# A change to a kernel

A Trainium2 kernel in raw Bass. Each change is traced through the code before it is run; then its result is given, and at the end why.

## The inputs

From the reference program:

~~~python
D_MODEL = 1024
BATCH = 1
SEQ = 128
DEPTH = 2
DEC_BATCH = 1
DEC_SEQ = 256
PAST_LEN = 128
GRID_W = 64
ROPE_BASE = 10000.0
EPS = 1e-6
Q_BLOCK = 128
N_ATTN = (DEPTH + 1) // 2
N_SSD = DEPTH // 2
A_HEADS = 4
A_DQK = 64
A_DV = 2 * A_DQK
A_QK_W = A_HEADS * 2 * A_DQK
A_V_W = A_HEADS * A_DV
B_HEADS = 4
B_NOPE = 128
B_ROPE = 64
B_DQK = B_NOPE + B_ROPE
B_DV = 128
B_Q_LORA = 384
B_KV_LORA = 256
ATTN_SPLITS = (A_QK_W, 2 * A_QK_W, 2 * A_QK_W + A_V_W, 2 * A_QK_W + A_V_W + B_Q_LORA,
               2 * A_QK_W + A_V_W + B_Q_LORA + B_KV_LORA)
ATTN_IN = 2 * A_QK_W + A_V_W + B_Q_LORA + B_KV_LORA + B_ROPE
ATTN_OUT = A_HEADS * A_DV + B_HEADS * B_DV
SSD_DI = 2 * D_MODEL
SSD_P = 64
SSD_H = SSD_DI // SSD_P
SSD_N = 128
SSD_G = 4
SSD_CONV = 3
SSD_CHUNK = 128
SSD_CONV_DIM = SSD_DI + 2 * SSD_G * SSD_N
SSD_IN = SSD_DI + SSD_CONV_DIM + 2 * SSD_H
SSD_SPLITS = (SSD_DI, SSD_DI + SSD_CONV_DIM)
XBC_SPLITS = (SSD_DI, SSD_DI + SSD_G * SSD_N)
N_EXPERTS = 16
TOP_K = 2
~~~

The reference program's inputs, by name, type and shape:

~~~text
x_prompt: float32 [1, 128, 1024]
x_sample: float32 [1, 256, 1024]
cache_a_k: float32 [1, 1, 128, 4, 2, 64]
cache_a_v: float32 [1, 1, 128, 4, 128]
cache_b_ckv: float32 [1, 1, 128, 256]
cache_b_krope: float32 [1, 1, 128, 64]
state_ssd: float32 [1, 1, 2, 32, 64, 128]
c: float32 [1, 1024]
c_ctx: float32 [1024]
mod_w: float32 [2, 1024, 6144]
mod_b: float32 [2, 6144]
norm1_g: float32 [2, 1024]
norm2_g: float32 [2, 1024]
attn_w_in: float32 [1, 1024, 2240]
a_qk_g: float32 [1, 2, 64]
a_lambda: float32 [1, 4, 64]
a_sub_g: float32 [1, 128]
b_qa_g: float32 [1, 384]
b_wq_up: float32 [1, 384, 768]
b_kva_g: float32 [1, 256]
b_wkv_up: float32 [1, 256, 1024]
b_qk_g: float32 [1, 2, 192]
attn_w_out: float32 [1, 1024, 1024]
ssd_w_in: float32 [1, 1024, 5184]
ssd_conv_w: float32 [1, 3, 3072]
ssd_conv_b: float32 [1, 3072]
ssd_dt_bias: float32 [1, 2, 32]
ssd_a_log: float32 [1, 2, 32]
ssd_d: float32 [1, 32]
ssd_norm_g: float32 [1, 2048]
ssd_w_out: float32 [1, 2048, 1024]
router_w: float32 [1024, 16]
router_bias: float32 [16]
moe_w_in: float32 [2, 16, 1024, 512]
moe_w_out: float32 [2, 16, 256, 1024]
shared_w_in: float32 [2, 1024, 512]
shared_w_out: float32 [2, 256, 1024]
~~~

## The kernel

This version passes the check below. Parts that the changes do not touch are left out, as marked.

~~~python
from contextlib import ExitStack
import numpy as np
import concourse.bass as bass
from concourse import mybir
F32 = mybir.dt.float32
F32R = mybir.dt.float32r
ALU = mybir.AluOpType
ACT = mybir.ActivationFunctionType
AX = mybir.AxisListType
P = 128
D = 1024
KC = D // P
# ... lines 13 to 15 left out
TILES = NTOK // P
# ... lines 17 to 28 left out
PAST = slice(128, 256)
# ... lines 30 to 33 left out
SSD_G = 4
XCH = 16
PIECE = 2048
RAW = 3
SPL = 3
JOB_BANKS = 6
# ... lines 40 to 45 stand in the diff
MOD_GROUPS = PIECE // 512
MOD_W = 2 * PIECE // P
D_EXP = 256
PER_GRP = NEXP // NGRP
# ... lines 50 to 54 left out
def expert_order():
    def up(i):
        return [f"u{i}_{part}" for part in range(UP_PARTS)]
    def down(i):
        return [f"d{i}_{part}" for part in range(DOWN_PARTS)]
# ... lines 60 to 66 left out
_VEC = [("c", 16), ("norm_g", 64), ("gq_a", 1), ("gk_a", 1), ("sub_g", 1), ("bqa_g", 3), ("bkva_g", 2),
        ("gq_bn", 1), ("gq_br", 1), ("gk_bn", 1), ("gk_br", 1), ("rbias", 16),
        ("conv_w", 72), ("conv_b", 24), ("ssd_d", 16), ("ssd_g", 16), ("dt_bias", 64), ("a_log", 64),
        ("router", 128)]
_KONST = [("ident", 128), ("ones", 128), ("eps", 1), ("one", 1), ("rank16", 16), ("rank4", 4)]
# ... lines 72 to 101 left out
def plan_jobs():
# ... lines 103 to 106 left out
    for u in range(len(UNITS) + 2):
        if u < len(UNITS):
            names += [f"S{u}_0", f"S{u}_1"] if UNITS[u][0] == "A" else [f"S{u}_0"]
        if turned_at(u) is not None:
            names.append(f"turn{turned_at(u)}")
        if u >= 2:
            names.append(f"W{u - 2}")
        if 0 <= u - SUM_AT < HEADS:
            names.append(f"N_o{u - SUM_AT}")
# ... lines 116 to 136 left out
    for hg in range(2 * SSD_G):
# ... lines 138 to 151 left out
JOB, BANK_OF = plan_jobs()
# ... lines 153 to 193 left out
def build(nc, inp, out):
    ctx = ExitStack()
    with ctx:
# ... lines 197 to 200 left out
            def put(self, name, shape, dt=F32):
                t = nc.alloc_sbuf_tensor_at(name, [P] + shape, dt, offset=self.at)
                self.at += (int(np.prod(shape)) * 4 + 31) // 32 * 32
                assert self.at <= self.end, (name, self.at)
                return t
# ... lines 206 to 288 left out
        xf = mz.put("xf", [XCH, NTOK])
# ... lines 290 to 292 left out
        bc = mz.put("bc", [8, NTOK])
        kssd = mz.put("kssd", [KSSD_W])
        dts_at = mz.at
        dts = mz.put("dts", [8, TILES * 64])
# ... lines 297 to 301 left out
        mk = Map(mz.at)
        s0 = mk.put("s0", [2, 512])
        s1a = mk.put("s1a", [512])
        s1b = nc.alloc_sbuf_tensor_at("s1b", [P, 512], F32, offset=dts_at + TILES * 64 * 4)
# ... lines 306 to 319 stand in the diff
        squares = [sq, sq, msq, ysq]
        bank = [ctx.enter_context(nc.psum_tensor(f"bank{i}", [P, 512], F32)) for i in range(8)]
        acs_dram = nc.dram_tensor("acs_rows", [64, NTOK], F32).ap()
        def sem(name):
            return ctx.enter_context(nc.semaphore(name))
        raw_in = [sem(f"raw_in{i}") for i in range(RAW)]
        hi_done, lo_done, mod_used = sem("hi_done"), sem("lo_done"), sem("mod_used")
        jobs_done = sem("jobs_done")
        bank_taken = [sem(f"bank_taken{i}") for i in range(JOB_BANKS)]
        tables_in, x_in, katt_in, cache_in, kssd_in = (
            sem("tables_in"), sem("x_in"), sem("katt_in"), sem("cache_in"), sem("kssd_in"))
        silc_zero, silc_ready = sem("silc_zero"), sem("silc_ready")
        modrow_ready, mod_turned, mod_ready = sem("modrow_ready"), sem("mod_turned"), sem("mod_ready")
        cos_done = sem("cos_done")
        rstd_ready, xr_ready = sem("rstd_ready"), sem("xr_ready")
        sq_ready, sq_used, h32_ready, hhi_ready, hlo_ready = (
            sem("sq_ready"), sem("sq_used"), sem("h32_ready"), sem("hhi_ready"), sem("hlo_ready"))
        dve_step = sem("dve_step")
        lam_in, lam_prod, lam_exp = sem("lam_in"), sem("lam_prod"), sem("lam_exp")
        asq_ready, rms_ready, roped = sem("asq_ready"), sem("rms_ready"), sem("roped")
        nmax_ready, w_ready = sem("nmax_ready"), sem("w_ready")
        o_done, o_taken, osq_ready, o_normed, ohi_ready, olo_ready = (
            sem("o_done"), sem("o_taken"), sem("osq_ready"), sem("o_normed"), sem("ohi_ready"), sem("olo_ready"))
        rhi_ready, rlo_ready, member_ready, groups_ready, place_ready, kmoe_in = (
            sem("rhi_ready"), sem("rlo_ready"), sem("member_ready"), sem("groups_ready"), sem("place_ready"),
            sem("kmoe_in"))
        hid_hi_ready, hid_lo_ready = sem("hid_hi_ready"), sem("hid_lo_ready")
        class LoopSems:
            def __init__(self, layer):
                def own(name):
                    return sem(f"{name}_{layer}")
# ... lines 351 to 362 left out
        y_zeroed = sem("y_zeroed")
        def block_count(eng):
            return eng.value_load(blk_grp[0:1, BLOCK_COLS:BLOCK_COLS + 1], min_val=MIN_BLOCKS, max_val=MAX_BLOCKS)
        def last_block(eng):
            return eng.value_load(blk_grp[0:1, BLOCK_COLS + 1:BLOCK_COLS + 2], min_val=MIN_BLOCKS - 1,
# ... lines 368 to 381 stand in the diff
        def v(name, i=0, n=None):
            a, b = VEC[name]
            return vec[:, a + i:(a + i + n if n else b)]
        def k(name, i=0, n=None):
            a, b = KONST[name]
            return kon[:, a + i:(a + i + n if n else b)]
# ... lines 388 to 396 left out
        def finished(eng, job):
            eng.wait_ge(jobs_done, job + 1)
        def taken(eng, job):
            b, before = BANK_OF[job]
            eng.wait_ge(bank_taken[b], before + 1)
# ... lines 402 to 408 left out
        def bk(job):
            return bank[BANK_OF[job][0]]
# ... lines 411 to 416 left out
        def _(sp):
# ... lines 418 to 427 left out
            def moe(layer):
# ... lines 429 to 431 left out
                for slot in range(SLOTS):
                    sp.sem_inc(ls.e_lo[slot], 1)
# ... lines 434 to 453 left out
        def _(pool):
            def low_part(q):
                pool.wait_ge(hi_done, q + 1)
                pos = AT[SPLITS[q]]
                pool.tensor_tensor(wlo[:, q % SPL, :], raw[:, pos % RAW, :], whi[:, q % SPL, :].bitcast(F32),
                                   ALU.subtract).then_inc(lo_done, 1)
            def moe(layer):
# ... lines 461 to 465 left out
                with pool.Fori(0, block_count(pool)) as it:
                    for j in range(GRP_UNITS):
                        if by_pool(j):
                            pool.wait_ge(ls.e_hi, it * GRP_UNITS + (j + 1))
                            pool.tensor_tensor(unit(wlo, j), unit(raw, j), unit(whi, j).bitcast(F32),
                                               ALU.subtract).then_inc(ls.e_lo[j % SLOTS], 1)
            nlow = [0]
            def low_to(name):
                while nlow[0] <= SPLIT_NO[name]:
                    low_part(nlow[0])
                    nlow[0] += 1
# ... lines 477 to 482 left out
            low_to("bqc2kr")
            scaled_x(0)
            low_to("va_hi")
            cos2 = ka("cos").unsqueeze(1).to_broadcast([P, 2, NLAT])
            pool.wait_ge(katt_in, 16)
            for i, tgt in enumerate(rope_targets(q_a, k_a, q_br, k_br)):
                finished(pool, JOB[f"rope{i}"])
                pool.tensor_tensor(tgt, tgt, cos2, ALU.mult).then_inc(cos_done, 1)
            low_to("sb0")
            scaled_x(1)
            low_to("sd0")
            moe(0)
# ... lines 495 to 525 stand in the diff
                                   ALU.subtract).then_inc(ylo_ready, 1)
            low_to("sb1")
            scaled_x(3)
            low_to("sd1")
            moe(1)
        @block.scalar
        def _(act):
# ... lines 533 to 550 left out
            def norm(phase, x_jobs):
# ... lines 552 to 559 left out
                took(act.activation(rstd[:, :], bk(n)[:, 0:NTOK], ACT.Sqrt, bias=k("eps"), scale=1.0 / D), n)
# ... lines 561 to 580 left out
            act.activation(lam[:, 2:4], lam[:, 0:2], ACT.Exp).then_inc(lam_exp, 1)
# ... lines 582 to 590 left out
            def b(job, w=NTOK):
                return bk(JOB[job])[:, 0:w]
# ... lines 593 to 652 left out
            for u in range(len(UNITS) + 2):
                if u < len(UNITS):
# ... lines 655 to 659 left out
                    for i in range(2 if kind == "A" else 1):
                        job = JOB[f"S{u}_{i}"]
                        took(act.activation(e_sb[:, u % 2, i, 0:nk], bk(job)[:, 0:nk], ACT.Exp,
                                            bias=stat[:, u % 2, i:i + 1], scale=1.0,
# ... lines 664 to 676 left out
                if 0 <= u - ROOT_AT < HEADS:
# ... lines 678 to 684 left out
                    took(act.activation(ars[:, i % 3, 0:NTOK], bk(n)[:, 0:NTOK], ACT.Sqrt, bias=k("eps"),
                                        scale=1.0 / P), n)
# ... lines 687 to 698 left out
            def moe(layer, x_jobs):
# ... lines 700 to 750 left out
                def result_hi(it):
                    act.wait_ge(ls.e_used[(GRP_UNITS - 1) % SLOTS], it * SLOT_USES + (1 + SLOT_USES))
                    for half in range(2):
                        act.copy(yhi_e[:, bass.ds(it, 1), half * 512:(half + 1) * 512],
                                 bank[Y_BANK + half][:, :].unsqueeze(1)).then_inc(ls.y_hi_ready, 1)
# ... lines 756 to 788 left out
                for slot in range(SLOTS):
                    act.sem_inc(ls.e_used[slot], 1)
# ... lines 791 to 812 left out
            took(act.copy(acsT[0:64, :], bk(n)[0:64, 0:NTOK]), n)
            act.activation(dts[:, 7, 0:64], v("a_log"), ACT.Exp).then_inc(dt_exp, 1)
            def conv_in(job, i):
# ... lines 816 to 818 left out
                act.copy(cv[:, i % 2, 1:1 + NPROMPT], bk(job)[:, 0:NPROMPT])
                took(act.copy(cv[:, i % 2, 2 + NPROMPT:2 + NTOK], bk(job)[:, NPROMPT:NTOK]), job)
            def conv_silu(i, dst, c):
                act.wait_ge(conv_ready, i + 1)
                bias = v("conv_b", c, 1)
                act.activation(dst[:, 0:NPROMPT], ct[:, i % 2, 0:NPROMPT], ACT.Silu, bias=bias)
                act.activation(dst[:, NPROMPT:NTOK], ct[:, i % 2, NPROMPT + 1:NTOK + 1], ACT.Silu,
                               bias=bias).then_inc(conv_out, 1)
            act.wait_ge(pads_ready, 1)
            chunk = [(JOB[f"bc{i}"], bc[:, i, :], XCH + i) for i in range(8)]
            chunk += [(JOB[f"xs{i}"], xf[:, i, :], i) for i in range(XCH)]
# ... lines 830 to 835 left out
            act.activation(dts[:, 2, :], dts[:, 1, :], ACT.Exp, scale=-1.0).then_inc(dt_exp, 1)
            act.wait_ge(dt_biased, 2)
            act.activation(dts[:, 5, :], dts[:, 3, :], ACT.Ln).then_inc(dt_ln, 1)
# ... lines 839 to 847 left out
            act.activation(dts[:, 6, :], bk(n)[:, 192:384], ACT.Exp)
            took(act.copy(dts[:, 5, :], bk(n)[:, 0:192]), n)
            n = JOB["cs1"]
            finished(act, n)
            took(act.activation(dts[:, 3, :], bk(n)[:, 0:192], ACT.Exp), n)
            conv_step(4)
            conv_step(5)
            split_to("xsw0")
            n = JOB["csT"]
            finished(act, n)
# ... lines 858 to 863 stand in the diff
                split_to(f"xsw{i + 1}" if i < 7 else "zw0")
                conv_step(8 + 2 * i)
                conv_step(9 + 2 * i)
            conv_step(24)
            for i in range(8):
                split_to(f"zw{i + 1}" if i < 7 else "sow0")
                for c in (2 * i, 2 * i + 1):
                    n = JOB[f"z{c}"]
                    finished(act, n)
                    took(act.activation(z[:, c, :], bk(n)[:, 0:NTOK], ACT.Silu), n)
# ... lines 874 to 886 stand in the diff
                    act.wait_ge(s0_decayed, 2 * (hg - 1))
                act.dma_start(s0[:, hg % 2, :].rearrange("p (r c) -> p r c", r=2),
                              inp["s0T"][:, :, hg * 256:(hg + 1) * 256]).then_inc(s0_in[hg % 2], 16)
            act.wait_ge(acs_out, 16)
# ... lines 891 to 893 left out
            fetch_rows(1)
            def turned_out(hg):
                if hg % 2 == 0:
                    n = JOB[f"bt{hg // 2}"]
# ... lines 898 to 926 stand in the diff
                        out_of(f"st{hg}_0", (pf[:, :], bk(JOB[f"st{hg}_0"])[:, 0:512]))
                        taken(act, JOB[f"st{hg}_0"])
                        for dr in range(2):
                            act.dma_start(out["new_s"][:, dr, hg * 256:(hg + 1) * 256],
                                          pf[:, dr * 256:(dr + 1) * 256]).then_inc(pf_out, 16)
                    if t == 1 and hg + 1 < 2 * SSD_G:
                        turned_out(hg + 1)
                        fetch_state(hg + 1)
            act.wait_ge(y_ready, 2 * SSD_G * TILES)
            def group_squares(g):
                for c in range(4 * g, 4 * g + 4):
# ... lines 938 to 941 left out
                    act.activation(ysq[:, c % 2, :], xf[:, c, :], ACT.Square).then_inc(ysq_ready, 1)
            group_squares(0)
            for g in range(SSD_G):
# ... lines 945 to 948 left out
                took(act.activation(yrs[:, g % 2, :], bk(n)[:, 0:NTOK], ACT.Sqrt, bias=k("eps"), scale=1.0 / 512), n)
                if g + 1 < SSD_G:
                    group_squares(g + 1)
                for c in range(4 * g, 4 * g + 4):
                    act.wait_ge(yn_ready, c + 1)
                    act.copy(yhi[:, c, :], xf[:, c, :]).then_inc(yhi_ready, 1)
            for i in range(3, KC):
                split_to(f"sow{i}")
            split_to("sa1")
            act.wait_ge(pf_out, 32 * 2 * SSD_G)
            moe(1, JOB["so0"])
        @block.vector
        def _(dve):
# ... lines 962 to 967 left out
            def add_mod(layer, s):
                in_core = (layer, s) in CORE_SETS
                job = JOB[f"turn{CORE_SETS.index((layer, s))}"] if in_core else None
                from_bank = bk(job) if in_core else bank[TURN_BANK]
# ... lines 972 to 980 left out
            def gains(phase):
                layer, which = divmod(phase, 2)
# ... lines 983 to 991 left out
            def norm(phase):
                layer, which = divmod(phase, 2)
                for kc in range(KC + 1):
                    if kc < KC:
# ... lines 996 to 998 left out
                        for cls, (a, e) in enumerate(CLASSES):
# ... lines 1000 to 1003 left out
                    if kc >= 1:
                        dve.wait_ge(hhi_ready, KC * phase + kc)
                        dve.tensor_tensor(hlo[:, kc - 1, :], normed(phase, kc - 1), hhi[:, kc - 1, :].bitcast(F32),
                                          ALU.subtract).then_inc(hlo_ready, 1)
# ... lines 1008 to 1119 left out
            def out_lo(h):
                dve.wait_ge(ohi_ready, h + 1)
                dve.tensor_tensor(hlo[:, h, :], o_sb[:, h, :], hhi[:, h, :].bitcast(F32), ALU.subtract).then_inc(
# ... lines 1123 to 1125 left out
            for u in range(len(UNITS) + 1):
# ... lines 1127 to 1137 left out
                if u >= 1:
# ... lines 1139 to 1142 left out
                    st = stat[:, w % 2, :]
# ... lines 1144 to 1149 left out
                    if kind == "A":
# ... lines 1151 to 1155 left out
                        dve.scalar_tensor_tensor(w_sb[:, w % 2, 0:nk], e_sb[:, w % 2, 0, 0:nk], st[:, 4:5],
                                                 e_sb[:, w % 2, 1, 0:nk], ALU.mult, ALU.subtract).then_inc(w_ready, 1)
# ... lines 1158 to 1275 left out
            def moe(layer):
# ... lines 1277 to 1279 left out
                dve.tensor_tensor(rlo[:, :, :], v("router").rearrange("p (k e) -> p k e", e=NEXP),
                                  rhi[:, :, :].bitcast(F32), ALU.subtract).then_inc(rlo_ready, 1)
# ... lines 1282 to 1289 left out
                for c in range(2):
                    dve.wait_ge(hid_hi_ready, 2 * layer + c + 1)
                    dve.tensor_tensor(hidlo[:, c, :], p2[:, c, :], hidhi[:, c, :].bitcast(F32),
                                      ALU.subtract).then_inc(hid_lo_ready, 1)
# ... lines 1294 to 1305 left out
                def low_e(it, j):
                    if not by_pool(j):
                        dve.wait_ge(ls.e_hi, it * GRP_UNITS + (j + 1))
                        dve.tensor_tensor(unit(wlo, j), unit(raw, j), unit(whi, j).bitcast(F32),
                                          ALU.subtract).then_inc(ls.e_lo[j % SLOTS], 1)
# ... lines 1311 to 1315 left out
                def turned_lo(it, i):
                    dve.wait_ge(ls.ht_hi_ready, it * PER_GRP + (i + 1))
                    dve.tensor_tensor(ht_lo[:, i % 2, :, :], bank[T_BANK + i % 2][:, 0:2 * P].rearrange(
                        "p (c t) -> p c t", c=2), ht_hi[:, i % 2, :, :].bitcast(F32), ALU.subtract).then_inc(
                        ls.ht_lo_ready, 1)
                def result_lo(it):
                    for half in range(2):
                        part = (slice(None), bass.ds(it, 1), slice(half * 512, (half + 1) * 512))
                        dve.wait_ge(ls.y_hi_ready, it * 2 + (half + 1))
                        dve.tensor_tensor(ylo_e[part], bank[Y_BANK + half][:, :].unsqueeze(1), yhi_e[part].bitcast(F32),
                                          ALU.subtract).then_inc(ls.y_lo_ready, 1)
                def one_block(it, last):
                    dve.tensor_copy(gate_now[:, :].unsqueeze(1), gates[:, bass.ds(it, 1), :]).then_inc(ls.gate_ready, 1)
# ... lines 1329 to 1371 left out
                for kc in range(KC):
                    residual(JOB[f"comb{layer}_{kc}"], layer, 5, kc)
# ... lines 1374 to 1389 left out
            took(dve.tensor_tensor(dts[:, 0, :].rearrange("p (t d) -> p t d", t=TILES),
                                   bk(n)[:, 0:192].rearrange("p (t d) -> p t d", t=TILES),
                                   v("dt_bias").unsqueeze(1).to_broadcast([P, TILES, 64]), ALU.add), n)
            taken(dve, n)
            dve.scalar_tensor_tensor(dts[:, 1, :], dts[:, 0, :], -1.0, dts[:, 0, :], ALU.mult, ALU.max).then_inc(
                dt_biased, 1)
            dve.wait_ge(dt_exp, 2)
            dve.tensor_scalar(dts[:, 3, :], dts[:, 2, :], 1.0, None, ALU.add).then_inc(dt_biased, 1)
            dve.wait_ge(dt_biased, 2)
            step(dve.tensor_scalar(dts[:, 4, :], dts[:, 3, :], -1.0, None, ALU.add))
            settle()
            step(dve.tensor_scalar(dts[:, 1, :], dts[:, 4, :], 0.0, None, ALU.is_equal))
            settle()
            step(dve.tensor_tensor(dts[:, 4, :], dts[:, 4, :], dts[:, 1, :], ALU.add))
            settle()
            step(dve.reciprocal(dts[:, 4, :], dts[:, 4, :]))
            dve.wait_ge(dt_ln, 1)
            step(dve.tensor_tensor(dts[:, 5, :], dts[:, 5, :], dts[:, 1, :], ALU.add))
            settle()
            step(dve.tensor_tensor(dts[:, 5, :], dts[:, 5, :], dts[:, 4, :], ALU.mult))
            settle()
            step(dve.tensor_tensor(dts[:, 5, :], dts[:, 5, :], dts[:, 2, :], ALU.mult))
            settle()
            step(dve.scalar_tensor_tensor(dts[:, 0, :], dts[:, 0, :], 0.0, dts[:, 5, :], ALU.max, ALU.add))
            settle()
            step(dve.tensor_scalar(dts[:, 7, 0:64], dts[:, 7, 0:64], -1.0, None, ALU.mult))
            settle()
            dve.tensor_tensor(dts[:, 1, :].rearrange("p (t d) -> p t d", t=TILES),
                              dts[:, 0, :].rearrange("p (t d) -> p t d", t=TILES),
                              dts[:, 7, 0:64].unsqueeze(1).to_broadcast([P, TILES, 64]), ALU.mult).then_inc(dt_ready, 1)
            def conv(i):
                job, c = (JOB[f"bc{i}"], XCH + i) if i < 8 else (JOB[f"xs{i - 8}"], i - 8)
                taken(dve, job)
                if i >= 2:
                    dve.wait_ge(conv_out, i - 1)
                w = NTOK + 1
                t = ct[:, i % 2, 0:w]
                step(dve.tensor_scalar(t, cv[:, i % 2, 0:w], v("conv_w", c, 1), None, ALU.mult))
                settle()
                step(dve.scalar_tensor_tensor(t, cv[:, i % 2, 1:1 + w], v("conv_w", 24 + c, 1), t, ALU.mult, ALU.add))
                settle()
                dve.scalar_tensor_tensor(t, cv[:, i % 2, 2:2 + w], v("conv_w", 48 + c, 1), t, ALU.mult,
                                         ALU.add).then_inc(conv_ready, 1)
            for i in range(4):
# ... lines 1434 to 1454 stand in the diff
                n = JOB[f"cb{g}"]
                finished(dve, n)
                if g:
                    dve.wait_ge(seg_masked, 12 * g)
                c3 = bk(n)[:, 0:NTOK].rearrange("p (t l) -> p t l", t=TILES)
                dve.tensor_tensor(cbm[:, 0, :, :], c3, ks("upto").unsqueeze(1).to_broadcast([P, TILES, P]), ALU.mult)
                took(dve.tensor_tensor(cbm[:, 1, :, :], c3, ks("since").unsqueeze(1).to_broadcast([P, TILES, P]),
                                       ALU.mult), n)
                taken(dve, n)
            def next_state(hg):
                dve.wait_ge(s0_in[hg % 2], 16 * (hg // 2 + 1))
                for dr, t in ((0, 1), (1, 2)):
                    h = dr * 32 + 4 * hg
                    dve.tensor_tensor(
                        s1[hg % 2][:, dr * 256:(dr + 1) * 256].rearrange("p (h d) -> p h d", h=4),
                        s0[:, hg % 2, dr * 256:(dr + 1) * 256].rearrange("p (h d) -> p h d", h=4),
                        dec3[:, t, h:h + 4].unsqueeze(2).to_broadcast([P, 4, 64]), ALU.mult).then_inc(s0_decayed, 1)
                n = JOB[f"st{hg}_1"]
# ... lines 1473 to 1506 stand in the diff
                    dve.tensor_tensor(s4, s4, cbm[:, dr, t, :].unsqueeze(1).to_broadcast([P, 4, P]),
# ... lines 1508 to 1517 stand in the diff
                    next_state(hg)
            gated(2 * SSD_G - 1, TILES - 1)
            for g in range(SSD_G):
# ... lines 1521 to 1524 left out
                for c in range(4 * g, 4 * g + 4):
                    dve.scalar_tensor_tensor(xf[:, c, :], xf[:, c, :], v("ssd_g", c, 1), r, ALU.mult,
# ... lines 1527 to 1531 left out
        def _(pe):
            def opened(job):
# ... lines 1534 to 1536 left out
                return bk(job)
# ... lines 1538 to 1543 left out
            def mod_piece(name):
# ... lines 1545 to 1552 left out
                for grp in range(MOD_GROUPS):
                    ins = pe.matmul(bank[MOD_BANK][32 * grp:32 * grp + 32, :], silc[:, m_, :],
                                    raw[:, pos % RAW, grp * 512:(grp + 1) * 512], start=m_ == 0, stop=m_ == KC - 1,
                                    skip_group_check=True)
                ins.then_inc(mod_used, 1)
            def turn_mod(layer, s):
# ... lines 1559 to 1563 left out
                for q in range(4):
                    ins = pe.transpose(dst[:, q * P:(q + 1) * P], modrow[:, q * P:(q + 1) * P], k("ident"))
# ... lines 1566 to 1573 left out
            def pair(name, jobs, rhi_, rlo_, kcs=KC, as_normed=False):
# ... lines 1575 to 1577 left out
                for c, job in enumerate(jobs):
# ... lines 1579 to 1585 left out
            def group(job, width, parts):
                dst = opened(JOB[job])[:, 0:width]
                for i, (lhs, rhs) in enumerate(parts):
# ... lines 1589 to 1872 left out
            for t in range(TILES):
                ins = pe.transpose(dst[:, t * 64:(t + 1) * 64], acsT[0:64, t * P:(t + 1) * P], k("ident")[0:64, 0:64])
# ... lines 1875 to 1878 left out
            dta = dts[:, 1, :].rearrange("p (t d) -> p t d", t=TILES)
            n = JOB["cs0"]
            dst = opened(n)[:, 0:384].rearrange("p (w t d) -> p w t d", w=2, t=TILES)
            for dr, name in enumerate(("upto", "since")):
                r = slice(32 * dr, 32 * dr + 32)
# ... lines 1884 to 1887 left out
            for dr in range(2):
                r = slice(32 * dr, 32 * dr + 32)
# ... lines 1890 to 1895 left out
            for t in range(TILES):
                ins = pe.transpose(dst[0:64, t * P:(t + 1) * P], dts[:, 5, t * 64:(t + 1) * 64], k("ident"))
# ... lines 1898 to 1903 left out
            pe.wait_ge(conv_out, 24)
            def turned(hg):
                if hg % 2 == 0:
                    g = hg // 2
                    dst = opened(JOB[f"bt{g}"])
                    for t in range(TILES):
                        ins = pe.transpose(dst[:, t * P:(t + 1) * P], bc[:, g, t * P:(t + 1) * P], k("ident"))
                    ins.then_inc(jobs_done, 1)
                    dst = opened(JOB[f"cb{g}"])
                    for t in range(TILES):
                        ts = slice(t * P, (t + 1) * P)
                        ins = pe.matmul(dst[:, ts], bc[:, g, ts], bc[:, 4 + g, ts], start=True, stop=True)
                    ins.then_inc(jobs_done, 1)
                for j, tiles in enumerate(((0, 1), (2,))):
                    dst = opened(JOB[f"xt{hg}_{j}"])
                    for a, t in enumerate(tiles):
                        for c in range(2):
                            ins = pe.transpose(dst[:, (2 * a + c) * P:(2 * a + c + 1) * P],
                                               xf[:, 2 * hg + c, t * P:(t + 1) * P], k("ident"))
                    ins.then_inc(jobs_done, 1)
            def states(hg):
                taken(pe, JOB[f"bt{hg // 2}"])
                pe.wait_ge(xw_ready, 4 * hg + 4)
                for j in range(2):
                    dst = opened(JOB[f"st{hg}_{j}"])
                    for a in range(2):
                        t = 0 if j == 0 else 1 + a
                        ins = pe.matmul(dst[:, a * 256:(a + 1) * 256], btok[:, t, :], xw[:, 2 * j + a, :],
                                        start=True, stop=True)
                    ins.then_inc(jobs_done, 1)
# ... lines 1934 to 1951 stand in the diff
                            first_chunk = (t == 1) if dr == 0 else (t == 2)
                            st = s0[:, hg % 2, :] if first_chunk else s1[hg % 2][:, :]
# ... lines 1954 to 1963 stand in the diff
            for hg in range(2 * SSD_G):
                outputs(hg, 0)
                if hg + 1 < 2 * SSD_G:
                    turned(hg + 1)
                outputs(hg, 1)
                outputs(hg, 2)
                if hg + 1 < 2 * SSD_G:
# ... lines 1971 to 1979 left out
            def out_parts(i):
                wh = piece(whi, f"sow{i}").rearrange("p (k f) -> p k f", k=XCH)
                wl = piece(wlo, f"sow{i}").rearrange("p (k f) -> p k f", k=XCH)
                return wh, wl
            def out_chunks(jobs, g):
                for kc in range(4 * g, 4 * g + 4):
                    pe.wait_ge(ylo_ready, kc + 1)
                    for i in jobs:
                        wh, wl = out_parts(i)
                        ins = mm3(bk(JOB[f"so{i}"])[:, 0:NTOK], wh[:, kc, :], wl[:, kc, :], yhi[:, kc, :],
# ... lines 1990 to 1994 left out
            for i in range(SPL):
                split_in(f"sow{i}")
                opened(JOB[f"so{i}"])
            for g in range(SSD_G):
                out_chunks(range(SPL), g)
                if g + 2 < SSD_G:
                    group_sum(g + 2)
            for i in range(SPL, KC):
                split_in(f"sow{i}")
                opened(JOB[f"so{i}"])
                for g in range(SSD_G):
# ... lines 2006 to 2055 left out
def lay_experts(a):
    out = np.empty((DEPTH, NGRP, GRP_UNITS, P, UNIT), np.float32)
    for layer in range(DEPTH):
        for g in range(NGRP):
            for j, name in enumerate(EXPERT_ORDER):
                e, part = g * PER_GRP + int(name[1]), int(name[3])
# ... lines 2062 to 2145 left out
~~~

## The check

Each version is built for the chip and then run in the instruction-level simulator with its race detector on. The run must end, and the outputs must be finite and agree with the reference within bounds. A version can fail by a data race, a semaphore race, a deadlock, NaN or inf, wrong values, a read of memory that it has not written, or a refusal by the build. The simulator fills memory that was never written with NaN and refuses most reads of bytes that still belong to an earlier tile.

## Change 1, to the kernel above

~~~diff
--- before.py
+++ after.py
@@ -40,6 +40,8 @@
 CORE_BANKS = 5
 O_BANK = 5
 MOD_BANK = 7
+ROWS = 4
+TINY = 1e-36
 TURN_BANK = 6
 MOD_SETS = 6 * D // PIECE
 MOD_PIECES = KC
@@ -306,14 +308,13 @@
         s1 = (s1a, s1b)
         pf = mk.put("pf", [512])
         xw = mk.put("xw", [4, 256])
-        rowb = mk.put("rowb", [2, 2, 512])
+        cbm = mk.put("cbm", [2, TILES, P])
+        dskip = mk.put("dskip", [2, 2, P])
         seg = mk.put("seg", [2, 2, 512])
         mh = Map(low, free)
-        ce = mh.put("ce", [2, 2, 512])
+        rowb = mh.put("rowb", [ROWS, 2, 512])
         xtok = mh.put("xtok", [2, TILES, 256])
         btok = mh.put("btok", [TILES, P])
-        cbm = mh.put("cbm", [2, TILES, P])
-        xdt = mh.put("xdt", [2, 2, 256])
         mg = Map(low, free)
         ysq = mg.put("ysq", [2, NTOK])
         yrs = mg.put("yrs", [2, NTOK])
@@ -368,14 +369,15 @@
                                   max_val=MAX_BLOCKS - 1)
         dt_biased, dt_exp, dt_ln, dt_ready, acs_out, rowb_in = (
             sem("dt_biased"), sem("dt_exp"), sem("dt_ln"), sem("dt_ready"), sem("acs_out"),
-            [sem("rowb_in0"), sem("rowb_in1")])
+            [sem(f"rowb_in{i}") for i in range(ROWS)])
         pads_ready, conv_ready, conv_out = sem("pads_ready"), sem("conv_ready"), sem("conv_out")
         wdt_ready, xw_ready, cb_ready, s0_in, s0_decayed, s1_ready, pf_out = (
             sem("wdt_ready"), sem("xw_ready"), sem("cb_ready"), [sem("s0_in0"), sem("s0_in1")], sem("s0_decayed"), sem("s1_ready"),
             sem("pf_out"))
-        seg_ready, seg_exp, seg_masked, row_exp, ce_ready, xdt_ready, y_ready = (
-            sem("seg_ready"), sem("seg_exp"), sem("seg_masked"), sem("row_exp"), sem("ce_ready"),
-            sem("xdt_ready"), sem("y_ready"))
+        seg_clamped, seg_exp, seg_masked, row_exp, ce_ready, dskip_ready, y_ready = (
+            sem("seg_clamped"), sem("seg_exp"), sem("seg_masked"), sem("row_exp"), sem("ce_ready"),
+            sem("dskip_ready"), sem("y_ready"))
+        dt_floor, dt_log, bias_ready = sem("dt_floor"), sem("dt_log"), sem("bias_ready")
         ysq_ready, ysq_used, yn_ready, yhi_ready, ylo_ready = (
             sem("ysq_ready"), sem("ysq_used"), sem("yn_ready"), sem("yhi_ready"), sem("ylo_ready"))
         stores = sem("stores")
@@ -495,31 +497,45 @@
             low_to("bc23")
             scaled_x(2)
             low_to("zw7")
-            dt3 = dts[:, 0, :].rearrange("p (t d) -> p t d", t=TILES)
+            wdt3 = dts[:, 4, :].rearrange("p (t d) -> p t d", t=TILES)
+            def weighted_x(hg):
+                taken(pool, JOB[f"xt{hg}_1"])
+                if hg:
+                    finished(pool, JOB[f"st{hg - 1}_1"])
+                for i, (t, dr) in enumerate(((0, 0), (0, 1), (1, 0), (2, 1))):
+                    h = dr * 32 + 4 * hg
+                    pool.tensor_tensor(
+                        xw[:, i, :].rearrange("p (h d) -> p h d", h=4),
+                        xtok[:, hg % 2, t, :].rearrange("p (h d) -> p h d", h=4),
+                        wdt3[:, t, h:h + 4].unsqueeze(2).to_broadcast([P, 4, 64]), ALU.mult).then_inc(xw_ready, 1)
+            def skip_weights(hg):
+                if hg >= 2:
+                    finished(pool, JOB[f"y{hg - 2}_2"])
+                for c in range(2):
+                    pool.tensor_tensor(dskip[:, hg % 2, c, :], k("ident"),
+                                       v("ssd_d", 2 * hg + c, 1).to_broadcast([P, P]), ALU.mult).then_inc(
+                        dskip_ready, 1)
             pool.wait_ge(wdt_ready, 1)
+            pool.wait_ge(conv_out, 24)
+            skip_weights(0)
+            skip_weights(1)
+            weighted_x(0)
             for hg in range(2 * SSD_G):
-                for t in range(TILES):
+                for t in range(1, TILES):
                     n = TILES * hg + t
-                    if t == 0:
-                        taken(pool, JOB[f"xt{hg}_1"])
-                    if n >= 2:
-                        finished(pool, JOB[f"y{(n - 2) // TILES}_{(n - 2) % TILES}"])
                     for dr in range(2):
-                        h = dr * 32 + 4 * hg
+                        i = (hg * 2 + t - 1) * 2 + dr
+                        pool.wait_ge(row_exp, i + 1)
+                        e4 = rowb[:, n % ROWS, dr, :].rearrange("p (h l) -> p h l", h=4)
                         pool.tensor_tensor(
-                            xdt[:, n % 2, dr, :].rearrange("p (h d) -> p h d", h=4),
-                            xtok[:, hg % 2, t, :].rearrange("p (h d) -> p h d", h=4),
-                            dt3[:, t, h:h + 4].unsqueeze(2).to_broadcast([P, 4, 64]), ALU.mult).then_inc(xdt_ready, 1)
-                    if t == 0 and hg % 2 == 0 and hg:
-                        low_to(f"sow{hg // 2 - 1}")
-                    if t:
-                        for dr in range(2):
-                            i = (hg * 2 + t - 1) * 2 + dr
-                            pool.wait_ge(row_exp, i + 1)
-                            e4 = ce[:, n % 2, dr, :].rearrange("p (h l) -> p h l", h=4)
-                            pool.tensor_tensor(
-                                e4, e4, bc[:, 4 + hg // 2, t * P:(t + 1) * P].unsqueeze(1).to_broadcast([P, 4, P]),
-                                ALU.mult).then_inc(ce_ready, 1)
+                            e4, e4, bc[:, 4 + hg // 2, t * P:(t + 1) * P].unsqueeze(1).to_broadcast([P, 4, P]),
+                            ALU.mult).then_inc(ce_ready, 1)
+                    if t == 1 and hg >= 1 and hg + 1 < 2 * SSD_G:
+                        skip_weights(hg + 1)
+                if hg + 1 < 2 * SSD_G:
+                    weighted_x(hg + 1)
+                if hg % 2 == 1 and hg + 1 < 2 * SSD_G:
+                    low_to(f"sow{hg // 2}")
             for c in range(XCH):
                 pool.wait_ge(yhi_ready, c + 1)
                 pool.tensor_tensor(ylo[:, c, :], xf[:, c, :], yhi[:, c, :].bitcast(F32),
@@ -858,6 +874,8 @@
             took(act.copy(acsT[0:64, :], bk(n)[0:64, 0:NTOK]), n)
             taken(act, n)
             act.dma_start(acs_dram, acsT[0:64, :]).then_inc(acs_out, 16)
+            act.wait_ge(dt_floor, 1)
+            act.activation(dts[:, 7, :], dts[:, 7, :], ACT.Ln).then_inc(dt_log, 1)
             conv_step(6)
             conv_step(7)
             for i in range(8):
@@ -874,13 +892,11 @@
             split_to("sow2")
             def fetch_rows(n):
                 hg, t = n // TILES, n % TILES
-                if n >= 2:
-                    act.wait_ge(seg_ready, 2 * (n - 1))
                 for dr in range(2):
                     h = dr * 32 + 4 * hg
-                    act.dma_start(rowb[:, n % 2, dr, :].rearrange("p (h l) -> p h l", h=4),
+                    act.dma_start(rowb[:, n % ROWS, dr, :].rearrange("p (h l) -> p h l", h=4),
                                   acs_dram[h:h + 4, t * P:(t + 1) * P].partition_broadcast(P)).then_inc(
-                        rowb_in[n % 2], 16)
+                        rowb_in[n % ROWS], 16)
             def fetch_state(hg):
                 if hg >= 2:
                     finished(act, JOB[f"y{hg - 2}_2"])
@@ -898,29 +914,32 @@
                     out_of(f"bt{hg // 2}", (btok[:, :, :], bk(n)[:, 0:NTOK].rearrange("p (t n) -> p t n", t=TILES)))
                 if hg >= 2:
                     act.wait_ge(xw_ready, 4 * (hg - 1))
-                    act.wait_ge(xdt_ready, 2 * TILES * (hg - 1))
+                    finished(act, JOB[f"y{hg - 2}_2"])
                 out_of(f"xt{hg}_0", (xtok[:, hg % 2, 0:2, :],
                                      bk(JOB[f"xt{hg}_0"])[:, 0:512].rearrange("p (t c) -> p t c", t=2)))
                 out_of(f"xt{hg}_1", (xtok[:, hg % 2, 2, :], bk(JOB[f"xt{hg}_1"])[:, 0:256]))
-            nexp = 0
+            bias3 = dts[:, 7, :].rearrange("p (t d) -> p t d", t=TILES)
             turned_out(0)
+            act.wait_ge(bias_ready, 1)
             for hg in range(2 * SSD_G):
                 for t in range(TILES):
                     n = TILES * hg + t
-                    if t:
-                        act.wait_ge(rowb_in[n % 2], 32 * (n // 2 + 1))
-                        if n >= 2:
-                            finished(act, JOB[f"y{(n - 2) // TILES}_{(n - 2) % TILES}"])
-                        for dr in range(2):
-                            act.activation(ce[:, n % 2, dr, :], rowb[:, n % 2, dr, :], ACT.Exp).then_inc(row_exp, 1)
-                            nexp += 1
-                    for dr in range(2):
-                        act.wait_ge(seg_ready, 2 * n + dr + 1)
-                        act.activation(seg[:, n % 2, dr, :], seg[:, n % 2, dr, :], ACT.Exp).then_inc(seg_exp, 1)
-                    if t:
-                        act.wait_ge(row_exp, nexp)
+                    if n >= 2:
+                        finished(act, JOB[f"y{(n - 2) // TILES}_{(n - 2) % TILES}"])
                     if n + 2 < 6 * SSD_G:
                         fetch_rows(n + 2)
+                    for dr in range(2):
+                        act.wait_ge(seg_clamped, 2 * n + dr + 1)
+                        for i in range(4):
+                            h = dr * 32 + 4 * hg + i
+                            part = seg[:, n % 2, dr, i * P:(i + 1) * P]
+                            ins = act.activation(part, part, ACT.Exp,
+                                                 bias=bias3[:, t, h:h + 1], scale=1.0)
+                        ins.then_inc(seg_exp, 1)
+                    if t:
+                        for dr in range(2):
+                            act.activation(rowb[:, n % ROWS, dr, :], rowb[:, n % ROWS, dr, :], ACT.Exp).then_inc(
+                                row_exp, 1)
                     if t == 0:
                         if hg:
                             act.wait_ge(pf_out, 32 * hg)
@@ -1434,21 +1453,23 @@
                 conv(i)
             taken(dve, JOB["cs1"])
             dve.tensor_tensor(dts[:, 4, :], dts[:, 3, :], dts[:, 0, :], ALU.mult).then_inc(wdt_ready, 1)
-            for i in range(4, 24):
+            dve.tensor_scalar(dts[:, 7, :], dts[:, 0, :], TINY, None, ALU.max).then_inc(dt_floor, 1)
+            for i in range(4, 12):
+                conv(i)
+            dve.wait_ge(dt_log, 1)
+            dve.tensor_tensor(dts[:, 7, :], dts[:, 7, :], dts[:, 5, :], ALU.subtract).then_inc(bias_ready, 1)
+            for i in range(12, 24):
                 conv(i)
             def gated(hg, t):
                 n = JOB[f"y{hg}_{t}"]
                 ts = slice(t * P, (t + 1) * P)
                 finished(dve, n)
-                for c in range(2):
-                    ins = dve.scalar_tensor_tensor(xf[:, 2 * hg + c, ts], xf[:, 2 * hg + c, ts],
-                                                   v("ssd_d", 2 * hg + c, 1), bk(n)[:, c * P:(c + 1) * P],
-                                                   ALU.mult, ALU.add)
+                both = slice(2 * hg, 2 * hg + 2)
+                ins = dve.tensor_tensor(xf[:, both, ts], bk(n)[:, 0:2 * P].rearrange("p (c l) -> p c l", c=2),
+                                        z[:, both, ts], ALU.mult)
                 took(ins, n)
                 taken(dve, n)
-                both = slice(2 * hg, 2 * hg + 2)
-                dve.tensor_tensor(xf[:, both, ts], xf[:, both, ts], z[:, both, ts], ALU.mult).then_inc(y_ready, 1)
-            acs3 = dts[:, 5, :].rearrange("p (t d) -> p t d", t=TILES)
+                dve.sem_inc(y_ready, 1)
             dec3 = dts[:, 6, :].rearrange("p (t d) -> p t d", t=TILES)
             dve.wait_ge(kssd_in, 32)
             def masked_cb(g):
@@ -1473,34 +1494,24 @@
                 finished(dve, n)
                 dve.wait_ge(s0_decayed, 2 * (hg + 1))
                 took(dve.tensor_tensor(s1[hg % 2][:, :], s1[hg % 2][:, :], bk(n)[:, 0:512], ALU.add), n)
-            def segments(n):
+            acs3 = dts[:, 5, :].rearrange("p (t d) -> p t d", t=TILES)
+            def clamped(n):
                 hg, t = divmod(n, TILES)
-                dve.wait_ge(rowb_in[n % 2], 32 * (n // 2 + 1))
+                dve.wait_ge(rowb_in[n % ROWS], 32 * (n // ROWS + 1))
                 if n >= 2:
                     finished(dve, JOB[f"y{(n - 2) // TILES}_{(n - 2) % TILES}"])
                 for dr in range(2):
-                    for i in range(4):
-                        h = dr * 32 + 4 * hg + i
-                        ins = dve.tensor_scalar(seg[:, n % 2, dr, i * P:(i + 1) * P],
-                                                rowb[:, n % 2, dr, i * P:(i + 1) * P],
-                                                acs3[:, t, h:h + 1], 0.0, ALU.subtract, ALU.min)
-                    ins.then_inc(seg_ready, 1)
-            def weighted_x(hg):
-                taken(dve, JOB[f"xt{hg}_1"])
-                if hg:
-                    finished(dve, JOB[f"st{hg - 1}_1"])
-                for i, (t, dr) in enumerate(((0, 0), (0, 1), (1, 0), (2, 1))):
                     h = dr * 32 + 4 * hg
-                    dve.tensor_tensor(
-                        xw[:, i, :].rearrange("p (h d) -> p h d", h=4),
-                        xtok[:, hg % 2, t, :].rearrange("p (h d) -> p h d", h=4),
-                        wdt3[:, t, h:h + 4].unsqueeze(2).to_broadcast([P, 4, 64]), ALU.mult).then_inc(xw_ready, 1)
-            wdt3 = dts[:, 4, :].rearrange("p (t d) -> p t d", t=TILES)
-            weighted_x(0)
+                    dve.tensor_tensor(seg[:, n % 2, dr, :].rearrange("p (h l) -> p h l", h=4),
+                                      rowb[:, n % ROWS, dr, :].rearrange("p (h l) -> p h l", h=4),
+                                      acs3[:, t, h:h + 4].unsqueeze(2).to_broadcast([P, 4, P]),
+                                      ALU.min).then_inc(seg_clamped, 1)
             masked_cb(0)
-            segments(0)
+            clamped(0)
             for n in range(TILES * 2 * SSD_G):
                 hg, t = divmod(n, TILES)
+                if n + 1 < TILES * 2 * SSD_G:
+                    clamped(n + 1)
                 for dr in range(2):
                     dve.wait_ge(seg_exp, 2 * n + dr + 1)
                     s4 = seg[:, n % 2, dr, :].rearrange("p (h l) -> p h l", h=4)
@@ -1508,10 +1519,6 @@
                                       ALU.mult).then_inc(seg_masked, 1)
                 if n % 6 == 5 and hg + 1 < 2 * SSD_G:
                     masked_cb(n // 6 + 1)
-                if n + 1 < TILES * 2 * SSD_G:
-                    segments(n + 1)
-                if t == 2 and hg + 1 < 2 * SSD_G:
-                    weighted_x(hg + 1)
                 if n:
                     gated((n - 1) // TILES, (n - 1) % TILES)
                 if t == 0:
@@ -1934,18 +1941,25 @@
             def outputs(hg, t):
                 n = TILES * hg + t
                 dst = opened(JOB[f"y{hg}_{t}"])
+                taken(pe, JOB[f"xt{hg}_1"])
+                pe.wait_ge(dskip_ready, 2 * hg + 2)
+                def skip(c):
+                    pe.matmul(dst[:, c * P:(c + 1) * P], dskip[:, hg % 2, c, :],
+                              xf[:, 2 * hg + c, t * P:(t + 1) * P], start=True, stop=False, skip_group_check=True)
+                skip(0)
                 pe.wait_ge(seg_masked, 2 * n + 2)
-                pe.wait_ge(xdt_ready, 2 * n + 2)
                 if t:
                     pe.wait_ge(ce_ready, 4 * hg + 2 * t)
                     pe.wait_ge(s0_in[hg % 2], 16 * (hg // 2 + 1))
                     taken(pe, JOB[f"st{hg}_1"])
                 for c in range(2):
+                    if c:
+                        skip(1)
                     terms = []
                     for dr in range(2):
                         for p_ in range(2):
                             i = 2 * c + p_
-                            terms.append((p_, xdt[:, n % 2, dr, i * 64:(i + 1) * 64],
+                            terms.append((p_, xtok[:, hg % 2, t, i * 64:(i + 1) * 64],
                                           seg[:, n % 2, dr, i * P:(i + 1) * P]))
                     if t:
                         for dr in range(2):
@@ -1954,10 +1968,10 @@
                             for p_ in range(2):
                                 i = 2 * c + p_
                                 o = dr * 256 + i * 64
-                                terms.append((p_, st[:, o:o + 64], ce[:, n % 2, dr, i * P:(i + 1) * P]))
+                                terms.append((p_, st[:, o:o + 64], rowb[:, n % ROWS, dr, i * P:(i + 1) * P]))
                     for j, (p_, lhs, rhs) in enumerate(terms):
                         ins = pe.matmul(dst[64 * p_:64 * p_ + 64, c * P:(c + 1) * P], lhs, rhs,
-                                        start=j < 2, stop=j >= len(terms) - 2, skip_group_check=True)
+                                        start=False, stop=j >= len(terms) - 2, skip_group_check=True)
                 ins.then_inc(jobs_done, 1)
             turned(0)
             states(0)
~~~

### Trace

1. Hunks in order.
   - Constants: ROWS=4, TINY=1e-36.
   - Maps: cbm and dskip join mk in place of rowb. mh now holds rowb[4,2,512], xtok and btok; ce and xdt go.
   - Semaphores: four rowb_in; new seg_clamped, dskip_ready, dt_floor, dt_log, bias_ready.
   - Pool: weighted_x moves here, skip_weights is new, ce becomes an in-place product on rowb, sow low parts move.
   - ACT: Ln on dts[7]; fetch_rows gated by y; seg Exp with a per-head bias; row Exp in place.
   - DVE: floor, bias, clamped, shorter gated; weighted_x removed.
   - PE: skip matmuls, xtok as lhs, rowb as rhs, start=False for terms.

2. Space. mh before: 8192+6144+1536+3072+4096 = 23040 B. After: 16384+6144+1536 = 24064 B, 1024 more. mk loses 8192 and gains 3072+2048, so it shrinks by 3072. `free` is in left-out lines, so no limit total can be formed.

3. Algebra. Slot 7 becomes ln(max(dt,TINY)) − acs_s. ACT computes exp(min(acs_l, acs_s) + ln dt − acs_s) = dt·exp(min(acs_l−acs_s,0)). That is the old factor with dt moved from xdt into seg, so xtok may be the unweighted lhs. The exponent never exceeds ln dt, so it cannot overflow, and masked entries are finite times 0. TINY is a normal fp32 value with log about −83. Rounding is of the order of acs's own rounding.

4. dts[7] lifetime. Is the old a_log content still needed? Its last printed read is the product into dts[1] at dt_ready; the floor follows much later on DVE and writes all 192 columns. ACT does `wait_ge(dt_floor, 1)`, Ln, dt_log; DVE waits dt_log, subtracts dts[5]; ACT waits bias_ready before its loop. dts[5] was copied from cs0 before cs1 was taken, and DVE has `taken(dve, JOB["cs1"])`. s1b starts at dts byte 768 and ends at 2816, inside slot 3; slot 7 starts at 5376. No overlap.

5. Can Ln block? DVE issues the floor before conv(4). ACT reaches the wait after conv_step(5), whose body is left out; anything it needs of conv(4) lies after the floor, and the floor needs only cs1. DVE's dt_log wait follows conv(11); ACT put Ln before conv_step(6). No circle.

6. rowb slots. fetch_rows(0) and (1) run before the loop, then n+2 at trip n. At n=2, row 4 goes to slot 0, formerly row 0, after finished y0_0. y0_0 waited seg_masked 2, behind seg_exp, behind seg_clamped, so clamped(0) has read. At n=3, row 5 reuses slot 1: y0_1 waited ce_ready 2, after Pool, after row Exp. Last is n=21: row 23 into slot 3 after y of 19. Counts: clamped(4) waits rowb_in[0] ≥ 32, (4//4+1)=2, so 64; two DMAs of 16 per use give 64. The earlier pair was already waited by clamped(0), so increments from different uses cannot mix.

7. In-place Exp on rowb: could it destroy what clamped reads? ACT waits seg_clamped 2n+1 and 2n+2 before the row Exp. Pool waits row_exp (hg*2+t-1)*2+dr+1: hg=0 t=1 gives 1,2; hg=7 t=2 gives 31,32, with two per trip at t>0. PE waits ce_ready 4hg+2t: 2, 4, ..., 32. These match.

8. Is the low region free when the first rows land? Its earlier tenants are in left-out lines. ACT issues the fetch after finishing z15, conv_step(24) and acs_out, so at least the convolution and projection reads shown are over. On the other side, mg's ysq is written after y_ready 24, which follows the last y. cbm and dskip sit at mk offset 4096+2048+2048+4096 = 12288 onward, within the old rowb's bytes; their first writes come after conv_out 24 (cb0 on PE, and Pool's own wait). Earlier tenants that far up are not shown.

9. seg. clamped(n+1) now precedes the masks of n. It writes slot (n+1)%2, last read by y(n−1), and waits for that y. Does y(n−1) need anything DVE has yet to do? Its masks are from trip n−1. n=1: y0_0 is waited by clamped(2) and needs no state. n=2: y0_1 needs st0_1 taken, done by next_state(0) in trip 0. n=5: y1_1 follows turned(2) on PE with cb1 opened; cb1 is taken later in trip 5, but y1_1 needs only its own bank. With six banks in turn that bank was st1_1's, taken in trip 3. y1_2, awaited in trip 6, would follow y1_0's bank, gated in trip 4. The plan's body is left out; its usual order gives no circle.

10. Pool order. weighted_x(0) needs xt0_1 taken, which turned_out(0) gives before ACT waits bias_ready. weighted_x(hg+1) comes after ce of t=2; ACT took xt(hg+1) in its t=1 trip; PE's states(hg+1) comes after y(hg)_2, which needs that ce already. xw waits finished st(hg)_1. skip_weights(2) at hg=1 waits y0_2 for slot 0; dskip_ready reaches 6 and PE wants 2·2+2=6. The last is 16 for hg=7. low_to at hg=1,3,5 covers sow0 to sow2, whose high parts ACT split before its loop. All Pool operands are in SBUF.

11. xtok. turned_out(2) overwrites slot 0 after xw_ready 4 and finished y0_2, so both Pool and PE readers are closed. PE gets `taken(pe, JOB[f"xt{hg}_1"])` before the terms.

12. PSUM accumulation. skip(0) has start=True over all 128 partitions, columns 0:128, giving D·x. Terms for c=0 then add. skip(1) starts again in the same bank: does it ruin c=0? The Trainium skill's PSUM page says a starting matmul clears bits over the bank and quadrants, not data; c=0 has had its last term by then, so its sums stay. c=1 adds onto skip(1). The last two terms stop both halves. The lhs diagonal is ident[k,m]·d[k], which scales row m by d[m].

13. gated. DVE reads one PSUM and one SBUF operand, shapes [P,2,128] alike. PE's skip reads xf before y finishes, and DVE writes after. y_ready now comes from `dve.sem_inc` following `taken(dve, n)`, which waits the completion increment of the product itself; so the sequencer-only increment is not early. 24 increments meet the wait 2*4*3.

14. cbm reuse: masked_cb(1) waits seg_masked 12 and stands after the masks of n=5, giving 12. The removed waits on seg_ready, xdt_ready and nexp have no remaining users in the printed lines.

15. Weighing. No printed line yields a fault. The riskiest access is the DMA into a rowb slot whose row was rewritten by ACT and Pool; `finished(act, JOB[f"y{(n - 2) // TILES}_{(n - 2) % TILES}"])` closes it. What remains open is the 1 KiB growth and the earlier tenants of the moved buffers. The forecast is a pass.

Verdict before the run: it passes the check (chance of passing: 80 in 100).

### Result

The version passed the check. It also gave the right result on a Trainium2 chip.

## Why change 1 passed

A near version produced NaN or inf:

~~~text
NonfiniteError: dt.float32@rowb_134_set+640:[[4096, 128], [1, 128]]_acted has 1776 nonfinite elements, 10.83984375%
~~~

From that version to this one (the hunks that bear on the fault; 6 others are left out):

~~~diff
--- before.py
+++ after.py
@@ -42,5 +42,5 @@
 MOD_BANK = 7
 ROWS = 4
-TINY, HUGE = 1e-36, 3e38
+TINY = 1e-36
 TURN_BANK = 6
 MOD_SETS = 6 * D // PIECE
@@ -929,10 +929,10 @@
                     if n + 2 < 6 * SSD_G:
                         fetch_rows(n + 2)
-                    act.wait_ge(rowb_in[n % ROWS], 32 * (n // ROWS + 1))
                     for dr in range(2):
+                        act.wait_ge(seg_clamped, 2 * n + dr + 1)
                         for i in range(4):
                             h = dr * 32 + 4 * hg + i
-                            ins = act.activation(seg[:, n % 2, dr, i * P:(i + 1) * P],
-                                                 rowb[:, n % ROWS, dr, i * P:(i + 1) * P], ACT.Exp,
+                            part = seg[:, n % 2, dr, i * P:(i + 1) * P]
+                            ins = act.activation(part, part, ACT.Exp,
                                                  bias=bias3[:, t, h:h + 1], scale=1.0)
                         ins.then_inc(seg_exp, 1)
@@ -1495,12 +1495,27 @@
                 dve.wait_ge(s0_decayed, 2 * (hg + 1))
                 took(dve.tensor_tensor(s1[hg % 2][:, :], s1[hg % 2][:, :], bk(n)[:, 0:512], ALU.add), n)
+            acs3 = dts[:, 5, :].rearrange("p (t d) -> p t d", t=TILES)
+            def clamped(n):
+                hg, t = divmod(n, TILES)
+                dve.wait_ge(rowb_in[n % ROWS], 32 * (n // ROWS + 1))
+                if n >= 2:
+                    finished(dve, JOB[f"y{(n - 2) // TILES}_{(n - 2) % TILES}"])
+                for dr in range(2):
+                    h = dr * 32 + 4 * hg
+                    dve.tensor_tensor(seg[:, n % 2, dr, :].rearrange("p (h l) -> p h l", h=4),
+                                      rowb[:, n % ROWS, dr, :].rearrange("p (h l) -> p h l", h=4),
+                                      acs3[:, t, h:h + 4].unsqueeze(2).to_broadcast([P, 4, P]),
+                                      ALU.min).then_inc(seg_clamped, 1)
             masked_cb(0)
+            clamped(0)
             for n in range(TILES * 2 * SSD_G):
                 hg, t = divmod(n, TILES)
+                if n + 1 < TILES * 2 * SSD_G:
+                    clamped(n + 1)
                 for dr in range(2):
                     dve.wait_ge(seg_exp, 2 * n + dr + 1)
                     s4 = seg[:, n % 2, dr, :].rearrange("p (h l) -> p h l", h=4)
-                    dve.scalar_tensor_tensor(s4, s4, HUGE, cbm[:, dr, t, :].unsqueeze(1).to_broadcast([P, 4, P]),
-                                             ALU.min, ALU.mult).then_inc(seg_masked, 1)
+                    dve.tensor_tensor(s4, s4, cbm[:, dr, t, :].unsqueeze(1).to_broadcast([P, 4, P]),
+                                      ALU.mult).then_inc(seg_masked, 1)
                 if n % 6 == 5 and hg + 1 < 2 * SSD_G:
                     masked_cb(n // 6 + 1)
~~~

The risk is an exponential that leaves fp32 range. `cbm` multiplies the unwanted entries by zero only after `Exp`, so `Exp` itself must stay finite there too. In this version `clamped` writes min(row, `acs3`) into `seg` with `ALU.min`, and the bias is ln dt minus the same `acs3` value. The exponent therefore never exceeds about ln dt, and `seg_clamped` orders the clamp before `Exp`.

The near version ran `Exp` straight from `rowb` with that bias. Entries on the wrong side of the mask then had a large positive exponent. Its `HUGE` minimum came only later, on DVE, after the infinity had been produced.

The message names the ACT result of a `rowb` operand. Partition step 4096 is 4 × 2 × 512, and offset 640 is 512 + 128: slot 0, dr 1, i 1. 1776 of 16384 elements is 10.83984375%. The trip is not named; n = 0, which makes it head 33, is likely.

The deciding rule comes from the message: a nonfinite activation result ends the run, whatever would be done with it afterwards. Whether the late minimum would have rescued the value on a chip was not run.

The trace in hindsight. The forecast was right. Step 3 decided it: "The exponent never exceeds ln dt, so it cannot overflow, and masked entries are finite times 0." Step 12 closed the PSUM risk: skip(1) clears bits only after the last c=0 term. Step 4 placed slot 7 at byte 5376, clear of `s1b`, which ends at 2816. Step 9's bank order rests on the left-out job plan, and steps 2 and 8 left open `free` and the earlier tenants. The result settles these for the built program: it fitted, ended without a reported race and was right on the chip. Step 8 did not mention that `seg` also moves, from offset 20480 to 17408 in its map.

To carry over. When a change folds a subtraction into the bias of an `Exp` whose unwanted entries are masked afterwards, check that the exponent is bounded before the activation on the masked side too; a minimum applied after it comes too late for this checker.
